# A change to a kernel

A Trainium2 kernel in raw Bass. Each change is traced through the code before it is run; then its result is given, and at the end why.

## The inputs

From the reference program:

~~~python
D_MODEL = 1024
BATCH = 1
SEQ = 1024
DEPTH = 1
DSA_HEADS = D_MODEL // 128
DSA_HEAD_DIM = 64
DSA_LATENT = D_MODEL // 8
IDX_HEADS = 4
IDX_DIM = 32
TOPK_MAX = 256
DIFF_HEADS = D_MODEL // 256
DIFF_QK_DIM = 64
DIFF_V_DIM = 2 * DIFF_QK_DIM
DSA_OUT = DSA_HEADS * DSA_HEAD_DIM
DIFF_OUT = DIFF_HEADS * DIFF_V_DIM
MIX_WIDTH = DSA_OUT + DIFF_OUT
IN_SPLITS = (DSA_HEADS * DSA_HEAD_DIM,
             DSA_LATENT,
             IDX_HEADS * IDX_DIM,
             IDX_DIM,
             IDX_HEADS,
             DIFF_HEADS * 2 * DIFF_QK_DIM,
             DIFF_HEADS * 2 * DIFF_QK_DIM,
             DIFF_HEADS * DIFF_V_DIM)
IN_WIDTH = sum(IN_SPLITS)
Q_BLOCK = 128
N_GROUPS = 4
EXPERTS_PER_GROUP = 8
N_EXPERTS = N_GROUPS * EXPERTS_PER_GROUP
EXPERT_TOPK = 2
D_EXPERT = D_MODEL // 4
EPS = 1e-6
kernel_name = "hybrid_dsa_diffattn_hmoe_block"
_drawn_inputs = setup_inputs
def setup_inputs(seed: int = 0) -> dict:
    key = jax.random.key(seed)
    ks = jax.random.split(key, 26)
    f32 = jnp.float32
    D = D_MODEL
    def nrm(k, shape, std):
        return jax.random.normal(k, shape, f32) * std
    def gain(k, shape):
        return 1.0 + 0.05 * jax.random.normal(k, shape, f32)
    return {
        "x": nrm(ks[0], (BATCH, SEQ, D), 1.0),
        "c": nrm(ks[1], (BATCH, D), 1.0),
        "w_ada": nrm(ks[2], (DEPTH, D, 6 * D), 0.5 * D ** -0.5),
        "b_ada": nrm(ks[3], (DEPTH, 6 * D), 0.02),
        "g_attn": gain(ks[4], (DEPTH, D)),
        "w_in": nrm(ks[5], (DEPTH, D, IN_WIDTH), D ** -0.5),
        "g_kv": gain(ks[6], (DEPTH, DSA_LATENT)),
        "w_uk": nrm(ks[7], (DEPTH, DSA_HEADS, DSA_LATENT, DSA_HEAD_DIM), DSA_LATENT ** -0.5),
        "w_uv": nrm(ks[8], (DEPTH, DSA_HEADS, DSA_LATENT, DSA_HEAD_DIM), DSA_LATENT ** -0.5),
        "lam_q1": nrm(ks[9], (DEPTH, DIFF_QK_DIM), 0.1),
        "lam_k1": nrm(ks[10], (DEPTH, DIFF_QK_DIM), 0.1),
        "lam_q2": nrm(ks[11], (DEPTH, DIFF_QK_DIM), 0.1),
        "lam_k2": nrm(ks[12], (DEPTH, DIFF_QK_DIM), 0.1),
        "g_sub": gain(ks[13], (DEPTH, DIFF_V_DIM)),
        "w_out": nrm(ks[14], (DEPTH, MIX_WIDTH, D), MIX_WIDTH ** -0.5),
        "g_moe": gain(ks[15], (DEPTH, D)),
        "w_group": nrm(ks[16], (DEPTH, D, N_GROUPS), D ** -0.5),
        "b_group": nrm(ks[17], (DEPTH, N_GROUPS), 0.01),
        "w_router": nrm(ks[18], (DEPTH, D, N_EXPERTS), D ** -0.5),
        "b_router": nrm(ks[19], (DEPTH, N_EXPERTS), 0.01),
        "w_gate": nrm(ks[20], (DEPTH, N_EXPERTS, D, D_EXPERT), D ** -0.5),
        "w_up": nrm(ks[21], (DEPTH, N_EXPERTS, D, D_EXPERT), D ** -0.5),
        "w_down": nrm(ks[22], (DEPTH, N_EXPERTS, D_EXPERT, D), D_EXPERT ** -0.5),
        "g_final": gain(ks[23], (D,)),
    }
def setup_inputs(seed=0):
    import zlib
    import numpy as np
    out = dict(_drawn_inputs(seed))
    spreads = {}
    factors = {'g_kv': 7.386,
     'lam_q1': 8.0,
     'lam_k1': 8.0,
     'lam_k2': 43.744,
     'g_sub': 5.134,
     'g_moe': 3.457,
     'b_group': 8.0,
     'b_router': 8.0,
     'lam_q2': 8.0}
    for name, (base, spread) in spreads.items():
        noise = np.random.default_rng([zlib.crc32(name.encode()), seed]).standard_normal(out[name].shape)
        drawn = base * np.exp(spread * noise) if base else spread * noise
        out[name] = __import__('jax').numpy.asarray(drawn.astype(out[name].dtype))
    for name, factor in factors.items():
        out[name] = (out[name] * factor).astype(out[name].dtype)
    return out
~~~

## The kernel

This version passes the check below. Parts that the changes do not touch are left out, as marked.

~~~python
import math
from contextlib import ExitStack
import concourse.bass as bass
from concourse import mybir
F32 = mybir.dt.float32
I32 = mybir.dt.int32
U32 = mybir.dt.uint32
BF16 = mybir.dt.bfloat16
ALU = mybir.AluOpType
ACT = mybir.ActivationFunctionType
AX_X = mybir.AxisListType.X
P = 128
BANK = 512
# ... lines 14 to 37 left out
def hybrid_layer(nc, x, c, w_ada, b_ada, g_attn, w_in, g_kv, w_uk, w_uv, lam_q1, lam_k1, lam_q2, lam_k2,
                 g_sub, w_out, g_moe, w_group, b_group, w_router, b_router, w_gate, w_up, w_down, g_final, out):
    _, S, D = x.shape
    T = S // P
    KC = D // P
    _, NH, LAT, DH = w_uk.shape
# ... lines 44 to 46 left out
    NE = w_router.shape[2]
    EPG = NE // NG
    NR = NG + NE
# ... lines 50 to 56 left out
    NDIFF = DIFF // DV
    TOPK = min(256, S // 4)
    T0 = TOPK // P
    EPS = 1e-6
    LAM0 = 0.8 - 0.6 * math.exp(0.0)
    NEG = -1e30
# ... lines 63 to 69 stand in the diff
    NOV = 30
    SPILLED = 6
    EARLY = 4
    IN_X = 2
    CHUNKS = [a for a in SEQ for _ in range(CAPS[a])]
    NSTEP = len(CHUNKS) // 4
    NT = NSTEP + NOV
# ... lines 77 to 82 left out
    UNITS = 4
# ... lines 84 to 92 left out
    parts, last_use = [], {}
# ... lines 94 to 116 left out
    y_dram = nc.dram_tensor("expert_rows", [2 * S, D], F32, kind="Internal").ap()
    ctx = ExitStack()
    with ctx:
        def sb(name, shape, dt=F32):
            return ctx.enter_context(nc.sbuf_tensor(name, shape, dt))
        def sem(name):
            return ctx.enter_context(nc.semaphore(name))
# ... lines 124 to 136 left out
        HT = sb("HT", [P, KC, S])
        QKV = sb("QKV", [P, 6 * 4096])
        X = sb("X", [P, 8192])
        SC = sb("SC", [P, SCW])
        BIAS = sb("BIAS", [P, 3, S])
        W7 = sb("W7", [P, 4 * S])
        R = sb("R", [P, S])
        ident = sb("ident", [P, P])
        ones = sb("ones", [P, P])
        earlier = sb("earlier", [P, P])
# ... lines 147 to 160 left out
        cact32 = sb("cact32", [P, KC, 32])
# ... lines 162 to 165 left out
        ss = sb("ss", [P, 4 * T])
# ... lines 167 to 171 left out
        wgr = sb("wgr", [P, KC, NR])
# ... lines 173 to 182 left out
        logits = sb("logits", [P, T, NR])
# ... lines 184 to 190 left out
        ovi = sb("ovi", [P, NOV + 2], I32)
        PS = ctx.enter_context(nc.psum_tensor("PS", [P, 8, BANK], F32))
# ... lines 193 to 196 left out
        lst, dst_rows = (SC[:, 4 * S + NT * i:4 * S + NT * (i + 1)].bitcast(I32) for i in range(2))
# ... lines 198 to 205 left out
        XT = X[:, :].rearrange("p (t d) -> p t d", t=T)
# ... lines 207 to 217 left out
        HF = HT[:, :, :].rearrange("p k n -> p (k n)")
# ... lines 219 to 253 left out
        ranked, rank_ps, rank_read, runs = sem("ranked"), sem("rank_ps"), sem("rank_read"), sem("runs")
# ... lines 255 to 258 left out
        lam_ready, lam_exp, op_sb = sem("lam_ready"), sem("lam_exp"), sem("op_sb")
        cols_ps, cols_sb, cexp_done, cact_done = sem("cols_ps"), sem("cols_sb"), sem("cexp_done"), sem("cact_done")
        sq_done, rstd_done, xn_done = sem("sq_done"), sem("rstd_done"), sem("xn_done")
        rstd_lat, rstd_x2, rstd_out = 3, 3, 3 + T
# ... lines 263 to 274 left out
        dchain, sel_done = sem("dchain"), sem("sel_done")
# ... lines 276 to 280 left out
        act_in = sem("act_in")
# ... lines 282 to 287 left out
        oh_done, route_done = sem("oh_done"), sem("route_done")
        gu_in = [sem(f"gu_in{i}") for i in range(GUS)]
        dn_in = [sem(f"dn_in{i}") for i in range(DNS)]
        xg_in = [sem(f"xg_in{i}") for i in range(2)]
        y_out = [sem(f"y_out{i}") for i in range(2)]
# ... lines 293 to 299 stand in the diff
                 QKV[:, 12288:16384], SC[:, 0:4096]]
        dn_at = [QKV[:, 4096:6144], QKV[:, 10240:12288], QKV[:, 18432:20480], QKV[:, 16384:18432], X[:, 4096:6144],
                 X[:, 6144:8192], BIAS[:, 0:2, :].rearrange("p a n -> p (a n)")]
# ... lines 303 to 321 stand in the diff
        pairs = lat_v[:, 256:512]
        ovc = lat_v[:, 256:256 + 5 * NE].rearrange("p (a e) -> p a e", e=NE)
        chosen, tally = (BIAS[:, 0, T * NE * i:T * NE * (i + 1)].rearrange("p (t e) -> p t e", t=T) for i in range(2))
        em, fell, gk = BIAS[:, 0, 512:512 + NE], BIAS[:, 0, 544:544 + NE], BIAS[:, 0, 576:576 + NG]
        past_row, slot_row = BIAS[:, 0, 640:768], BIAS[:, 0, 768:896]
        iota_last, iota_128, iota_1 = gkv[:, :], gsub[:, 0:NOV + 1], gsub[:, 64:64 + NOV]
# ... lines 328 to 330 left out
        low_tok, high_tok = by_slot(R[:, 0:8 * NSTEP], NSTEP), by_slot(R[:, 160:160 + 16 * NSTEP], 2 * NSTEP)
# ... lines 332 to 337 left out
        weight_is = R[:, 160:160 + 24 * NSTEP].bitcast(BF16).rearrange("p (k t a n) -> p k t a n", k=2, t=T, a=3)
# ... lines 339 to 346 left out
        def gate_up_load(sp, e, b, halves=(0, 1)):
# ... lines 348 to 353 left out
        passed, tables_set = sem("passed"), sem("tables_set")
# ... lines 355 to 360 stand in the diff
            eng.sem_inc(passed, 1)
        block = ctx.enter_context(nc.Block())
        @block.sync
        def _(sp):
            sp.dma_start(vrows[0:MODC, :], b_ada[0, 0:2 * D].rearrange("(j p) -> j p", p=P)).then_inc(vec_in, 16)
            for i, v in enumerate((c, g_attn)):
# ... lines 367 to 379 left out
            def b_load(r):
                sp.dma_start(brow[:, r % 2, :], b_ada[:, BANK * (4 + r):BANK * (5 + r)]).then_inc(b_in[r % 2], 16)
# ... lines 382 to 408 left out
            for r in range(NROW):
# ... lines 410 to 413 left out
                sp.dma_start(mod_dram[:, BANK * r:BANK * (r + 1)], mrow[r % 4]).then_inc(row_out[r % 4], 16)
# ... lines 415 to 419 left out
            for i in range(4, HALVES // 2):
# ... lines 421 to 426 stand in the diff
                sp.wait_ge(row_out[i], 4 * NROW)
            for i, src in enumerate((mod_dram[0, D:2 * D], mod_dram[0, 2 * D:3 * D], g_moe[0])):
# ... lines 429 to 431 left out
            sp.dma_start(gate_row, mod_dram[:, 0:D].partition_broadcast(P).rearrange("p o n -> p (o n)")
                         ).then_inc(vec_in, 16)
            sp.wait_ge(pv_done, GROUPS[NA])
            for t in range(T):
                sp.dma_start(XT[:, t, :], x_d[t]).then_inc(x_in[min(t, 1)], 16)
# ... lines 437 to 444 left out
            for t in range(SPILLED):
# ... lines 446 to 449 left out
                elif t == EARLY + 1:
# ... lines 451 to 453 left out
                    sp.wait_ge(op_sb, 2 * EARLY)
# ... lines 455 to 470 left out
            sp.wait_ge(route_done, 1)
# ... lines 472 to 476 left out
            sp.wait_ge(sel_ps, 5)
# ... lines 478 to 483 stand in the diff
                    for w in freed(n, GUS):
                        gate_up_load(sp, expert_of(w), w % GUS)
                if n >= 1:
# ... lines 487 to 492 stand in the diff
                e = sp.value_load(ovi[0:1, bass.ds(j, 1)], min_val=0, max_val=NE - 1)
                gate_up_load(sp, e, b)
                down_load(sp, e, b)
            with sp.If(n_ov > 0):
# ... lines 497 to 500 left out
                with sp.Fori(0, NOV // 2) as i:
                    for b in range(2):
                        with sp.If(n_ov > 2 * i + b):
                            sp.wait_ge(y_sb, 4 * i + 2 * (NSTEP + b + 1))
# ... lines 505 to 518 stand in the diff
            link = Chain(pool, pchain)
            pool.memset(ident[:, :], 0.0).then_inc(pchain, 1)
            pool.memset(earlier[:, :], 1.0).then_inc(pchain, 1)
            link.n = 2
            pool.wait_ge(pchain, 2)
            pool.affine_select(out=ident[:, :], in_=ident[:, :], compare_op=ALU.not_equal, fill=1.0, base=0,
                               pattern=[[-1, P]], channel_multiplier=1).then_inc(consts, 1)
            pool.memset(ones[:, :], 1.0).then_inc(consts, 1)
            pool.affine_select(out=earlier[:, :], in_=earlier[:, :], compare_op=ALU.is_ge, fill=0.0, base=-1,
                               pattern=[[1, P]], channel_multiplier=-1).then_inc(consts, 1)
            pool.memset(neghalf[:, :], -0.5).then_inc(consts, 1)
            pool.memset(part32[:, :], 1.0 / 32).then_inc(consts, 1)
            for odd, step in enumerate((1, -1)):
                pool.iota(iota_p[:, :].rearrange("p (g q o s) -> p q g o s", g=2, q=2, o=8)[:, odd],
                          pattern=[[2 * ROWS, 2], [step, 8], [8, 4]], base=(ROWS + 7) * odd, channel_multiplier=0,
                          allow_small_or_imprecise_dtypes=True).then_inc(consts, 1)
            pool.iota(tok1[:, :], pattern=[[0, 1]], base=1, channel_multiplier=1,
                      allow_small_or_imprecise_dtypes=True).then_inc(consts, 1)
            pool.iota(first_tok[:, :], pattern=[[S, 2], [P, T]], base=0, channel_multiplier=0,
                      allow_small_or_imprecise_dtypes=True).then_inc(consts, 1)
            pool.iota(iota_t[:, :], pattern=[[1, NT]], base=0, channel_multiplier=0,
                      allow_small_or_imprecise_dtypes=True).then_inc(consts, 1)
            pool.iota(tok[:, :], pattern=[[P, T]], base=0, channel_multiplier=1,
                      allow_small_or_imprecise_dtypes=True).then_inc(consts, 1)
            link(pool.iota(R[:, :], pattern=[[1, S]], base=P - S, channel_multiplier=-1,
                           allow_small_or_imprecise_dtypes=True))
            pool.affine_select(out=R[:, :], in_=R[:, :], compare_op=ALU.is_ge, fill=NEG, base=S - P,
                               pattern=[[-1, S]], channel_multiplier=1).then_inc(consts, 1)
            def rstd(col, n, width, scale=1.0):
                link(pool.tensor_scalar(ss[:, col:col + n], ss[:, col:col + n], 1.0 / width, EPS, ALU.mult, ALU.add))
                return pool.tensor_tensor(ss[:, col:col + n], ss[:, col:col + n], neghalf[:, 0:n], ALU.pow)
            for half in range(2):
                pool.wait_ge(sq_done, T // 2 * (half + 1))
                rstd(T // 2 * half, T // 2, D).then_inc(rstd_done, 1)
            pool.wait_ge(w_in_out, 16)
            pool.tensor_copy(WD[:, :, 0:LAT], WI[:, :, 0:LAT]).then_inc(wcopy, 1)
            pool.tensor_copy(WD[:, :, LAT:LAT + IH], WI[:, :, NIDX - IH:NIDX]).then_inc(wcopy, 1)
# ... lines 556 to 561 stand in the diff
                pool.wait_ge(ix_acc, IH * (i + 1))
                diag = SC[:, sc_off[t] + P * t:sc_off[t] + P * (t + 1)]
                pool.affine_select(out=diag, in_=diag, compare_op=ALU.is_ge, fill=LOW, base=0,
                                   pattern=[[-1, P]], channel_multiplier=1).then_inc(ix_mask, 1)
# ... lines 566 to 586 left out
            for t in range(T):
                pool.wait_ge(x2_sq, t + 1)
                rstd(2 * T + t, 1, D).then_inc(rstd_done, 1)
            def gather(n):
                if n >= 2:
                    pool.wait_ge(t_ps, n - 1)
                if n >= HELD:
                    m = n - HELD
                    pool.wait_ge(y_out[m % 2], 16 * (m // 2 + 1))
                pool.indirect_dma_start(out=held[n % HELD], out_offset=None, in_=h2_dram,
                                        in_offset=bass.IndirectOffsetOnAxis(ap=lst[:, n:n + 1].bitcast(U32), axis=0),
                                        bounds_check=S - 1, oob_is_err=False).then_inc(xg_in[n % 2], 16)
            def scatter(n):
# ... lines 600 to 606 stand in the diff
                pool.tensor_copy(idx[:, b:b + 1], lst[:, bass.ds(n, 1)]).then_inc(idx_done, 1)
                pool.tensor_copy(idx[:, b + 2:b + 3], dst_rows[:, bass.ds(n, 1)]).then_inc(idx_done, 1)
# ... lines 609 to 612 left out
                pool.indirect_dma_start(out=held[ob], out_offset=None, in_=h2_dram,
                                        in_offset=bass.IndirectOffsetOnAxis(ap=idx[:, b:b + 1].bitcast(U32), axis=0),
                                        bounds_check=S - 1, oob_is_err=False).then_inc(xg_in[ob], 16)
                pool.wait_ge(y_sb, 4 * i + 2 * (NSTEP + b + 1))
                settle(pool)
# ... lines 618 to 630 stand in the diff
                scatter(n)
            n_ov = pool.value_load(ovi[0:1, NOV:NOV + 1], min_val=0, max_val=NOV)
# ... lines 633 to 650 stand in the diff
        def _(act):
            act.wait_ge(cols_sb, 1)
            act.activation(cexp[:, :], cols[:, MODC:MODC + KC], ACT.Exp, scale=-1.0).then_inc(cexp_done, 1)
            for t in range(T):
# ... lines 655 to 657 left out
                act.activation(BIAS[:, 2, :], XT[:, t, :], ACT.Square, accum_out=ss[:, t:t + 1]).then_inc(sq_done, 1)
            for g in range(2 * KC):
                half, j = g // KC, g % KC
                if g not in xt_on_dve:
                    act.wait_ge(xt_ps, g + 1)
                    act.activation(HT[:, j, BANK * half:BANK * (half + 1)], PS[:, g % 4, :], ACT.Copy).then_inc(xt_act, 1)
# ... lines 664 to 669 left out
            act.dma_start(wuk[:, :, :], w_uk[0].rearrange("h c d -> c h d")).then_inc(act_in, 16)
            act.dma_start(wuv[:, :, :], w_uv[0].rearrange("h c d -> c h d")).then_inc(act_in, 16)
# ... lines 672 to 692 left out
            def keep_projected(p):
# ... lines 694 to 699 left out
                if slab < UNITS:
                    scale = qscale[:, slab:slab + 1]
                else:
                    scale = DH ** -0.5 * 2.0 ** (8 * (slab - UNITS + 1) // NDIFF) if slab < 2 * UNITS else 1.0
# ... lines 704 to 825 left out
            def ev_t(e, b):
# ... lines 827 to 829 left out
                for c_ in range(KC // 2):
                    at = slice(P * c_, P * (c_ + 1))
                    end = act.activation(hgT[b][:, at], PS[:, 0, at], ACT.Identity, bias=modc[:, 0, c_:c_ + 1],
                                         scale=gm[:, c_:c_ + 1])
# ... lines 834 to 853 left out
            act.wait_ge(route_done, 2)
            n_ov = act.value_load(ovi[0:1, NOV:NOV + 1], min_val=0, max_val=NOV)
            with act.If(n_ov > 0):
                with act.Fori(0, NOV // 2) as i:
                    for b in range(2):
                        with act.If(n_ov > 2 * i + b):
                            n = 2 * i + (NSTEP + b)
                            ev_t(n, over(b))
# ... lines 862 to 878 stand in the diff
            link = Chain(dve, dchain)
# ... lines 880 to 886 left out
            dve.tensor_copy(cact32[:, :, :], cact[:, :].unsqueeze(2).to_broadcast([P, KC, 32])).then_inc(cact_done, 1)
            dve.wait_ge(consts, 12)
            link(dve.tensor_reduce(fold[:, 0:ID], ident[:, :].rearrange("p (g n) -> p n g", g=4), AX_X, ALU.add))
            dve.tensor_copy(fold[:, ID:P].rearrange("p (g n) -> p g n", g=3),
                            fold[:, 0:ID].unsqueeze(1).to_broadcast([P, 3, ID])).then_inc(fold_done, 1)
            for u in range(UNITS):
                for m in range(2):
                    dve.memset(qscale[DH * m:DH * (m + 1), u:u + 1], DH ** -0.5 * 2.0 ** (8 * (2 * u + m + 1) // NH)
                               ).then_inc(dchain, 1)
            link.n += 2 * UNITS
            link(dve.tensor_scalar(cols[:, KC:2 * KC], cols[:, KC:2 * KC], 1.0, None, ALU.add))
            for t in range(T):
                dve.wait_ge(rstd_done, t // (T // 2) + 1)
                dve.tensor_scalar(XT[:, t, :], XT[:, t, :], ss[:, t:t + 1], None, ALU.mult).then_inc(xn_done, 1)
            def ada_sums(b, count):
# ... lines 902 to 906 left out
                dve.sem_inc(count, 1)
# ... lines 908 to 1169 left out
            def one_hots(chain, q0, n, tiles, slots, cols, got, rows, ready):
                reach, counted, row = cols
# ... lines 1172 to 1227 left out
            for t in range(T + 1):
                if t < T:
                    for h in range(2):
# ... lines 1231 to 1241 left out
                        if n < 2 * EARLY:
                            dve.tensor_tensor(proj[:, h, :], PS[:, n % 4, :], gate_row[:, part], ALU.mult
                                              ).then_inc(op_sb, 1)
                        else:
                            dve.wait_ge(out_row_in, 16)
                            by_block = lambda a: a.rearrange("p (k n) -> p k n", n=P)
                            dve.tensor_tensor(by_block(proj[:, h, :]), by_block(PS[:, n % 4, :]),
                                              gate_late[:, KC // 2 * h:KC // 2 * (h + 1), :], ALU.mult).then_inc(op_sb, 1)
                        dve.wait_ge(op_sb, n + 1)
# ... lines 1251 to 1254 left out
                        ins = dve.tensor_tensor(XT[:, t, part], proj[:, h, :], XT[:, t, part], ALU.add)
# ... lines 1256 to 1258 left out
                        dve.wait_ge(wgr_ready, 2)
                    route(t - 1)
# ... lines 1261 to 1283 stand in the diff
                link(dve.reciprocal(pg, pg))
                link(dve.tensor_scalar(w1, e2, 1.0, None, ALU.add))
# ... lines 1286 to 1288 left out
                root = ss[:, 2 * T:2 * T + T]
# ... lines 1290 to 1298 left out
            def spread_weights(low, tiles, out_):
                for a in range(3):
                    end = dve.scalar_tensor_tensor(out=out_[:, :, :, a, :], in0=low, scalar=0.0,
                                                   in1=weight_part[a].unsqueeze(3).to_broadcast([P, 2, T, tiles]),
                                                   op0=ALU.is_gt, op1=ALU.mult)
                    end.then_inc(weights_at, 1)
# ... lines 1305 to 1307 left out
            def place_overflow():
# ... lines 1309 to 1325 left out
                dve.tensor_scalar(lst[:, NSTEP:NT], PS[:, 3, 0:NOV], -1.0, None, ALU.add).then_inc(ov_list, 1)
                dve.tensor_scalar(dst_rows[:, NSTEP:NT], PS[:, 3, NOV:2 * NOV], -1.0, None, ALU.add).then_inc(ov_chain, 1)
# ... lines 1328 to 1333 left out
                dve.sem_inc(ov_list, 1)
# ... lines 1335 to 1339 left out
            def ev_y(e, buf, weight, is_first, counted):
                for h in range(2):
# ... lines 1342 to 1346 left out
                    dve.scalar_tensor_tensor(out=held[buf][:, part], in0=held[buf][:, part], scalar=is_first,
                                             in1=PS[:, 5 + h, :], op0=ALU.mult, op1=ALU.add).then_inc(y_sb, 1)
            def ev_t(e, b):
# ... lines 1350 to 1354 left out
                    end = dve.tensor_scalar(hgT[b][:, P * c_:P * (c_ + 1)], PS[:, 1, at], gm[:, c_:c_ + 1],
                                            modc[:, 0, c_:c_ + 1], ALU.mult, ALU.add)
# ... lines 1357 to 1369 stand in the diff
                if n + 2 < NSTEP:
                    ev_t(n + 2, n % 2)
# ... lines 1372 to 1382 stand in the diff
                        with dve.If(n_ov > 2 * i + b):
                            ev_t(2 * i + (NSTEP + b), over(b))
                            ev_hid(2 * i + (NSTEP + b), over(b), 6 * i + 3 * (NSTEP + b))
# ... lines 1386 to 1415 stand in the diff
            pe.wait_ge(consts, 12)
            pe.wait_ge(vec_in, 16 * 3)
            nv = MODC + 2 * KC
            pe.transpose(PS[:, 6, 0:nv], vrows, ident[0:nv, 0:nv]).then_inc(cols_ps, 1)
            def turn_x(half, js):
                pe.wait_ge(xn_done, 4 * half + 4)
                for j in js:
                    g = KC * half + j
                    if g >= 4 and g - 4 in xt_on_dve:
                        pe.wait_ge(xt_dve, xt_on_dve.index(g - 4) + 1)
# ... lines 1426 to 1678 left out
            def choose(q):
# ... lines 1680 to 1686 left out
                pe.matmul(at, earlier[:, :], chosen[:, q, :], start=(q == 0), stop=True).then_inc(rank_ps, 1)
# ... lines 1688 to 1697 left out
            def send_places():
                pe.wait_ge(op_sb, 2 * EARLY + 2)
                pe.wait_ge(ranked, 2)
                pe.matmul(PS[:, 1, 0:NE], tok[0:NE, 0:1].to_broadcast([NE, P]), place[:, 4 + NE:4 + 2 * NE], start=True,
                          stop=True).then_inc(sel_ps, 1)
                for i in range(2):
                    pe.wait_ge(ranked, 3 + i)
                    end = pe.matmul(PS[:, 0, NE * i:NE * (i + 1)], place[:, 2 + i:3 + i].to_broadcast([NE, P]),
                                     ident[0:NE, 0:NE], start=True, stop=True)
# ... lines 1707 to 1713 stand in the diff
                if t == 0:
                    pe.wait_ge(cols_sb, 2)
                    pe.wait_ge(wgr_in, 32)
                    for j in range(KC):
                        end = pe.matmul(PS[:, 7, 0:NR], mcol[:, j:j + 1].to_broadcast([P, P]), wgr[:, j, :],
                                         start=(j == 0), stop=(j == KC - 1))
                    end.then_inc(cols_ps, 1)
                if 1 <= t <= T:
                    q = t - 1
                    pe.wait_ge(x2_half, 2 * q + 2)
                    for h in range(2):
                        if q:
                            pe.wait_ge(h2T_sb, 2 * (q - 1) + h + 1)
                        for i in range(4):
# ... lines 1728 to 1733 stand in the diff
                    if t == EARLY + 1:
                        pe.wait_ge(runs, EARLY)
# ... lines 1736 to 1742 left out
                if 1 <= t <= T:
# ... lines 1744 to 1748 left out
                    for j in range(KC):
                        end = pe.matmul(PS[:, 6, 0:NR], h2T[:, q % 2, P * j:P * (j + 1)],
                                         wgr[:, j, :], start=(j == 0), stop=(j == KC - 1))
                    end.then_inc(lg_ps, 1)
                if t >= T:
                    choose(t - 2)
                if t == T:
# ... lines 1756 to 1762 stand in the diff
            keep_warm(6)
            pe.wait_ge(oh_done, 12)
            list_tokens(2, EARLY + 2, T, NSTEP, row_is, low_tok, high_tok, first=False).then_inc(sel_ps, 1)
            keep_warm(14)
            pe.wait_ge(route_done, 1)
# ... lines 1768 to 1775 left out
            def gate_up(e, b, parts, arrived):
                pe.wait_ge(t_sb, 2 * e + 2)
                for w, count in arrived:
                    pe.wait_ge(gu_in[w], 2 * count)
# ... lines 1780 to 1820 left out
            list_weights(6, 0, NSTEP, row_is, weight_is).then_inc(sel_ps, 1)
# ... lines 1822 to 1830 left out
            pe.wait_ge(route_done, 2)
            n_ov = pe.value_load(ovi[0:1, NOV:NOV + 1], min_val=0, max_val=NOV)
            with pe.If(n_ov > 0):
# ... lines 1834 to 1836 left out
                list_weights(3, 2 * NOV, NOV, ov_row_is, ov_weight_is).then_inc(sel_ps, 1)
                with pe.Fori(0, NOV // 2) as i:
                    for b in range(2):
                        with pe.If(n_ov > 2 * i + b):
# ... lines 1841 to 1843 left out
                            gate_up(n, over(b), [(b, 0, 4)], [(b, came(GUS))])
                            turn_hidden(n, over(b))
                            down_proj(n, over(b), [(b, 0, 4)], [(b, came(DNS))])
            def add_into(i, stationary, rows, start, stop):
                for h in range(2):
# ... lines 1849 to 1858 stand in the diff
    import numpy as _np
    import concourse.bacc as _bacc
# ... lines 1861 to 1873 left out
~~~

## The check

Each version is built for the chip and then run in the instruction-level simulator with its race detector on. The run must end, and the outputs must be finite and agree with the reference within bounds. A version can fail by a data race, a semaphore race, a deadlock, NaN or inf, wrong values, a read of memory that it has not written, or a refusal by the build. The simulator fills memory that was never written with NaN and refuses most reads of bytes that still belong to an earlier tile.

## Change 1, to the kernel above

~~~diff
--- before.py
+++ after.py
@@ -63,7 +63,7 @@
     LOW = -3.0e38
     FIXED = 0
     CAPS = [10, 5, 4, 4, 4, 4] + [3] * 7 + [2] * 9 + [1] * 10
-    SEQ = [25, 26, 5, 23, 3, 12, 31, 14, 29, 20, 0, 7, 9, 16, 17, 6, 27, 4, 28, 19, 21, 8, 13, 11, 18, 30, 1, 10, 2, 24, 22, 15]
+    SEQ = [10, 22, 30, 15, 24, 7, 0, 31, 18, 27, 9, 21, 29, 16, 12, 20, 19, 6, 14, 11, 5, 28, 17, 23, 3, 1, 8, 2, 25, 26, 13, 4]
     ROWS = 32
     GUS = 7
     DNS = 7
@@ -293,7 +293,8 @@
         idx_done, t_ps, t_sb, gu_ps, sg_done, hid_done, ht_ps, ht_sb, dn_ps, y_sb, rows_out = (
             sem(n) for n in ("idx_done", "t_ps", "t_sb", "gu_ps", "sg_done", "hid_done", "ht_ps",
                              "ht_sb", "dn_ps", "y_sb", "rows_out"))
-        yg_in = [sem(f"yg_in{i}") for i in range(T)]
+        yg_in = [sem(f"yg_in{i}") for i in range(4)]
+        yg_ahead, yg_again, marked, y_last = sem("yg_ahead"), sem("yg_again"), sem("marked"), sem("y_last")
         cb_done, fin_sq, fin_done, fin_out, mix_ps = (
             sem(n) for n in ("cb_done", "fin_sq", "fin_done", "fin_out", "mix_ps"))
         gu_at = [QKV[:, 0:4096], QKV[:, 6144:10240], QKV[:, 20480:24576], W7[:, :], X[:, 0:4096],
@@ -303,19 +304,36 @@
         WGU = [w.rearrange("p (g c n) -> p c g n", g=2, c=KC) for w in gu_at]
         WDN = [w.rearrange("p (c n) -> p c n", c=2) for w in dn_at]
         HELD = 5
-        held = [HF[:, a:a + 1024] for a in (0, 1024, 7168, 4096, 5120)]
+        held = [HF[:, a:a + 1024] for a in (7168, 0, 1024, 4096, 5120)]
         hgT = [HF[:, 2048 + 1024 * i:3072 + 1024 * i] for i in range(2)]
         sg = [HF[:, 6144 + 256 * i:6400 + 256 * i] for i in range(2)]
         hh_done, x2_half = sem("hh_done"), sem("x2_half")
         hidT = [HF[:, 6656 + 256 * i:6912 + 256 * i] for i in range(2)]
-        gfin = BIAS[:, 2, :]
-        mixed = (0, 2, 4, 6)
+        gfin = HF[:, 3072:3072 + D]
+        AHEAD, NLATE = 4, 3
+        LATE = NSTEP - NLATE
+        read = (4, 5, 6, 7)
+        last = (0, 1, 4, 5, 2, 6, 3, 7)
+        summed = (0, 1, 4, 5, 2, 6, 3, 7)
+        squared = HF[:, 6144:6144 + D]
+        wgr_room = wgr[:, :, :].rearrange("p k n -> p (k n)")
+        cact_room = cact32[:, :, :].rearrange("p k n -> p (k n)")
+        mark_room = [BIAS[:, 2, P * i:P * (i + 1)] for i in range(1, 8)] + [wgr_room[:, P * i:P * (i + 1)] for i in range(2)]
+        mark_room += [cact_room[:, 0:P], earlier[:, :], BIAS[:, 2, 0:P]]
+        marks = [mark_room[NLATE * i:NLATE * (i + 1)] for i in range(AHEAD)]
+        zero_rows = W7[:, D:2 * D]
+        iota_tok = BIAS[:, 2, 0:P]
+        late_tok = logits[:, :, :].rearrange("p t n -> p (t n)")[:, 2 * NT + 5 * T + NLATE:2 * NT + 5 * T + NLATE * (1 + AHEAD)].rearrange(
+            "p (i j) -> p i j", j=NLATE)
+        late_dst = logits[:, :, :].rearrange("p t n -> p (t n)")[:, 2 * NT + 5 * T:2 * NT + 5 * T + NLATE]
         logit_room = logits[:, :, :].rearrange("p t n -> p (t n)")
         row_weight, row_first = logit_room[:, 0:NT], logit_room[:, NT:2 * NT]
         weight_part = [logit_room[:, 2 * NT + T * a:2 * NT + T * (a + 1)].bitcast(BF16).rearrange("p (k t) -> p k t", k=2)
                        for a in range(3)]
         weight_rest = logit_room[:, 2 * NT + 3 * T:2 * NT + 5 * T].rearrange("p (k t) -> p k t", k=2)
-        yg = [[QKV[:, D * (2 * i + k):D * (2 * i + k + 1)] for k in range(2)] for i in range(T)]
+        assert max(last_use[25], last_use[26]) < LATE and GUS == 7 and DNS == 7
+        yg_home = [X[:, 2048 * i:2048 * (i + 1)] for i in range(4)] + [QKV[:, 2048 * i:2048 * (i + 1)] for i in range(4)]
+        yg = [[a[:, D * k:D * (k + 1)] for k in range(2)] for a in yg_home]
         pick = wuk[:, :, :].rearrange("p h d -> p (h d)").rearrange("p (k t e) -> p k t e", k=2, t=T)
         lat_v = wuv[:, :, :].rearrange("p h d -> p (h d)")
         rank_sb = lat_v[:, 0:T * NE].rearrange("p (t e) -> p t e", t=T)
@@ -355,6 +373,8 @@
         weights_at = sem("weights_at")
         def over(b):
             return (NSTEP + b) % 2
+        def scattered(b):
+            return len(range(b, LATE, 2))
         def uses(b):
             return len(range(b, NSTEP, 2))
         def settle(eng):
@@ -421,6 +441,11 @@
                 slab_load(i)
             sp.dma_start(wgr[:, :, 0:NG], w_group[0].rearrange("(j p) n -> p j n", p=P)).then_inc(wgr_in, 16)
             sp.dma_start(wgr[:, :, NG:NR], w_router[0].rearrange("(j p) n -> p j n", p=P)).then_inc(wgr_in, 16)
+            sp.wait_ge(tables_set, 2 * NE + 1)
+            for t in range(AHEAD):
+                for k in range(2):
+                    row = S * k + P * t
+                    sp.dma_start(y_dram[row:row + P, :], zero_rows).then_inc(yg_ahead, 16)
             sp.wait_ge(qk_done, NA)
             sp.dma_start(wo, w_out[0].rearrange("(k p) n -> p k n", p=P)).then_inc(w_in_out, 16)
             for i in range(4):
@@ -478,6 +503,10 @@
             sp.dma_start(out_row, mod_dram[:, 3 * D:4 * D].partition_broadcast(P).rearrange("p o n -> p (o n)")
                          ).then_inc(out_row_in, 16)
             down_load(sp, expert_of(6), 6)
+            def expert_rows(t, landed):
+                for k in range(2):
+                    row = S * k + P * t
+                    sp.dma_start(yg[t][k], y_dram[row:row + P, :]).then_inc(landed, 16)
             for n in range(NSTEP + 1):
                 if n < NSTEP:
                     sp.wait_ge(gu_ps, n + 1)
@@ -487,6 +516,11 @@
                     sp.wait_ge(dn_ps, 2 * n)
                     for w in freed(n - 1, DNS):
                         down_load(sp, expert_of(w), w % DNS)
+                    if n == LATE:
+                        for b in range(2):
+                            sp.wait_ge(y_out[b], 16 * scattered(b))
+                        for t in range(AHEAD):
+                            expert_rows(t, yg_in[t])
             sp.wait_ge(route_done, 2)
             n_ov = sp.value_load(ovi[0:1, NOV:NOV + 1], min_val=0, max_val=NOV)
             def overflow_load(j, b):
@@ -505,14 +539,17 @@
                             settle(sp)
                             with sp.If(n_ov > 2 * i + (b + 2)):
                                 overflow_load(2 * i + (b + 2), b)
+                sp.wait_ge(rows_out, 1)
+                sp.wait_ge(marked, NLATE * AHEAD + AHEAD)
+                for t in range(AHEAD):
+                    expert_rows(t, yg_again)
+            sp.wait_ge(marked, NLATE * AHEAD + AHEAD)
             sp.wait_ge(rows_out, 1)
-            for t in range(T):
-                for k in range(2):
-                    row = S * k + P * t
-                    sp.dma_start(yg[t][k], y_dram[row:row + P, :]).then_inc(yg_in[t], 16)
-            for t in range(T):
-                sp.wait_ge(fin_done, t + 1)
-                sp.dma_start(out[0, P * t:P * (t + 1), :], XT[:, t, :]).then_inc(fin_out, 16)
+            for i, t in enumerate(read):
+                expert_rows(t, yg_in[i])
+            for i, t in enumerate(last):
+                sp.wait_ge(fin_done, i + 1)
+                sp.dma_start(out[0, P * t:P * (t + 1), :], yg[t][0]).then_inc(fin_out, 16)
             sp.wait_ge(fin_out, 16 * T)
         @block.gpsimd
         def _(pool):
@@ -556,6 +593,7 @@
             for a in range(NE):
                 pool.memset(tables[:, 0, a:a + 1], float(ROWS * CAPS[a])).then_inc(tables_set, 1)
                 pool.memset(tables[:, 1, a:a + 1], float(ROWS * CHUNKS.index(a))).then_inc(tables_set, 1)
+            pool.memset(zero_rows, 0.0).then_inc(tables_set, 1)
             pool.wait_ge(lat_sq, T)
             rstd(T, T, LAT).then_inc(rstd_done, 1)
             for i, t in enumerate(sel_tiles):
@@ -600,7 +638,8 @@
                 pool.wait_ge(y_sb, 2 * n + 2)
                 pool.indirect_dma_start(out=y_dram, out_offset=bass.IndirectOffsetOnAxis(
                                             ap=dst_rows[:, n:n + 1].bitcast(U32), axis=0), in_=held[n % HELD], in_offset=None,
-                                        bounds_check=2 * S - 1, oob_is_err=False).then_inc(y_out[n % 2], 16)
+                                        bounds_check=2 * S - 1, oob_is_err=False
+                                        ).then_inc(y_out[n % 2] if n < LATE else y_last, 16)
             def overflow_rows(n, i, b):
                 ob = over(b)
                 pool.wait_ge(t_ps, n - 1)
@@ -618,13 +657,16 @@
                 pool.indirect_dma_start(out=y_dram, out_offset=bass.IndirectOffsetOnAxis(
                                             ap=idx[:, b + 2:b + 3].bitcast(U32), axis=0), in_=held[ob], in_offset=None,
                                         bounds_check=2 * S - 1, oob_is_err=False).then_inc(y_out[ob], 16)
-                pool.wait_ge(y_out[ob], i * 16 + 16 * (uses(ob) + 1))
+                pool.wait_ge(y_out[ob], i * 16 + 16 * (scattered(ob) + 1))
             pool.wait_ge(route_done, 1)
             for i in range(2):
                 pool.wait_ge(h2_out[i], 16 * (T // 2))
             for n in range(4):
                 gather(n)
+            pool.iota(iota_tok, pattern=[[1, P]], base=1, channel_multiplier=0,
+                      allow_small_or_imprecise_dtypes=True).then_inc(tables_set, 1)
             pool.wait_ge(route_done, 2)
+            pool.wait_ge(yg_ahead, 32 * AHEAD)
             for n in range(NSTEP):
                 if n + 4 < NSTEP:
                     gather(n + 4)
@@ -633,18 +675,20 @@
             with pool.If(n_ov > 0):
                 pool.wait_ge(ov_list, 2)
                 for b in range(2):
-                    pool.wait_ge(y_out[b], 16 * uses(b))
+                    pool.wait_ge(y_out[b], 16 * scattered(b))
+                pool.wait_ge(y_last, 16 * NLATE)
                 with pool.Fori(0, NOV // 2) as i:
                     for b in range(2):
                         with pool.If(n_ov > 2 * i + b):
                             overflow_rows(2 * i + (NSTEP + b), i, b)
                             settle(pool)
             for b in range(2):
-                pool.wait_ge(y_out[b], 16 * uses(b))
+                pool.wait_ge(y_out[b], 16 * scattered(b))
+            pool.wait_ge(y_last, 16 * NLATE)
             pool.sem_inc(rows_out, 1)
-            for t in range(T):
+            for i, t in enumerate(last):
                 mean = ss[:, 3 * T + t:3 * T + t + 1]
-                pool.wait_ge(fin_sq, t + 1)
+                pool.wait_ge(fin_sq, i + 1)
                 link(pool.tensor_tensor(mean, mean, eps_row[:, t:t + 1], ALU.add))
                 pool.tensor_tensor(mean, mean, neghalf[:, 0:1], ALU.pow).then_inc(rstd_done, 1)
         @block.scalar
@@ -862,17 +906,12 @@
                             ev_sg(n, over(b))
                             ev_h(n, over(b))
             act.dma_start(gfin, g_final.partition_broadcast(P)).then_inc(act_in, 16)
-            for t in range(T):
-                if t in mixed:
-                    i = mixed.index(t)
-                    act.wait_ge(mix_ps, i + 1)
-                    whole = PS[:, 2 * i:2 * i + 2, :].rearrange("p a n -> p (a n)")
-                else:
-                    act.wait_ge(cb_done, t // 2 + 1)
-                    whole = XT[:, t, :]
-                if t:
-                    act.wait_ge(fin_sq, t)
-                act.activation(HF[:, 0:D], whole, ACT.Square, scale=D ** -0.5,
+            for n, t in enumerate(last):
+                act.wait_ge(cb_done, summed.index(t) + 1)
+                whole = yg[t][0]
+                if n:
+                    act.wait_ge(fin_sq, n)
+                act.activation(squared, whole, ACT.Square, scale=D ** -0.5,
                                accum_out=ss[:, 3 * T + t:3 * T + t + 1]).then_inc(fin_sq, 1)
         @block.vector
         def _(dve):
@@ -1261,23 +1300,9 @@
             place_tokens(EARLY + 2, 2)
             dve.wait_ge(sel_ps, 4)
             dve.tensor_scalar(lst[:, 0:NSTEP], PS[:, 2, 0:NSTEP], -1.0, None, ALU.add).then_inc(route_done, 1)
-            dve.tensor_scalar(dst_rows[:, 0:NSTEP], PS[:, 2, NSTEP:2 * NSTEP], -1.0, None, ALU.add).then_inc(dchain, 1)
-            link.n += 1
             dve.tensor_tensor(gx[:, :, :], logits[:, :, 0:NG], vg.unsqueeze(2).to_broadcast([P, T, NG]), ALU.subtract
                               ).then_inc(e2_in, 1)
             dve.tensor_tensor(e2, v2, v1, ALU.subtract).then_inc(e2_in, 1)
-            dve.wait_ge(rank_ps, T + 1)
-            dve.memset(zeros, 0.0).then_inc(dchain, 1)
-            link.n += 1
-            link(dve.tensor_copy(rank_sb, rank))
-            link(dve.scalar_tensor_tensor(out=ni, in0=count, scalar=float(P - 1), in1=cap, op0=ALU.add,
-                                          op1=ALU.subtract))
-            link(dve.tensor_scalar(ni, ni, 7, None, ALU.arith_shift_right))
-            link(dve.tensor_scalar(n_over, ni, 0.0, None, ALU.max))
-            link(dve.tensor_tensor_scan(ov_end, zeros, n_over, 0.0, ALU.add, ALU.add))
-            link(dve.tensor_tensor(ov_base, ov_end, n_over, ALU.subtract))
-            link(dve.tensor_copy(ovi[:, NOV:NOV + 1], ov_end[:, NE - 1:NE]))
-            dve.sem_inc(route_done, 1)
             def weigh_experts():
                 dve.wait_ge(route_exp, 2)
                 link(dve.tensor_reduce(pg, gx[:, :, :], AX_X, ALU.add))
@@ -1357,13 +1382,36 @@
                 end.then_inc(t_sb, 1)
             dve.wait_ge(modc_set, 1)
             weigh_experts()
+            spread_weights(low_tok, NSTEP, weight_is)
             link(dve.tensor_scalar(row_first[:, 0:NSTEP], PS[:, 2, NSTEP:2 * NSTEP], float(S) + 0.5, None, ALU.is_lt))
-            spread_weights(low_tok, NSTEP, weight_is)
+            dve.tensor_scalar(dst_rows[:, 0:LATE], PS[:, 2, NSTEP:NSTEP + LATE], -1.0, None, ALU.add).then_inc(dchain, 1)
+            link.n += 1
+            link(dve.tensor_scalar(late_dst, PS[:, 2, LATE:NSTEP], P * AHEAD + 0.5, None, ALU.is_ge))
+            link(dve.tensor_tensor(late_dst, late_dst, PS[:, 2, NSTEP + LATE:2 * NSTEP], ALU.mult))
+            link(dve.tensor_scalar(dst_rows[:, LATE:NSTEP], late_dst, -1.0, None, ALU.add))
+            link(dve.tensor_copy(late_tok[:, 0, :], PS[:, 2, LATE:NSTEP]))
+            for i in range(1, AHEAD):
+                link(dve.tensor_scalar(late_tok[:, i, :], PS[:, 2, LATE:NSTEP], float(-P * i), None, ALU.add))
             ev_t(0, 0)
+            dve.wait_ge(rank_ps, T + 1)
+            dve.memset(zeros, 0.0).then_inc(dchain, 1)
+            link.n += 1
+            link(dve.tensor_copy(rank_sb, rank))
+            link(dve.scalar_tensor_tensor(out=ni, in0=count, scalar=float(P - 1), in1=cap, op0=ALU.add,
+                                          op1=ALU.subtract))
+            link(dve.tensor_scalar(ni, ni, 7, None, ALU.arith_shift_right))
+            link(dve.tensor_scalar(n_over, ni, 0.0, None, ALU.max))
+            link(dve.tensor_tensor_scan(ov_end, zeros, n_over, 0.0, ALU.add, ALU.add))
+            link(dve.tensor_tensor(ov_base, ov_end, n_over, ALU.subtract))
+            link(dve.tensor_copy(ovi[:, NOV:NOV + 1], ov_end[:, NE - 1:NE]))
+            dve.sem_inc(route_done, 1)
             dve.wait_ge(sel_ps, 5)
             link(keep_weights(0, PS[:, 6, 0:3 * NSTEP], NSTEP))
             ev_hid(0, 0, 0)
             ev_t(1, 1)
+            def add_pair(t):
+                dve.wait_ge(yg_in[t], 32)
+                dve.tensor_tensor(yg[t][0], yg[t][0], yg[t][1], ALU.add).then_inc(marked, 1)
             for n in range(NSTEP):
                 if n + 1 < NSTEP:
                     ev_hid(n + 1, (n + 1) % 2, 3 * n + 1)
@@ -1372,11 +1420,21 @@
                 if n == 0:
                     dve.wait_ge(out_row_in, 32)
                 ev_y(n, n % HELD, row_weight[:, n:n + 1], row_first[:, n:n + 1], 3 * n + (2 if n + 1 < NSTEP else 1))
+                if n == 3:
+                    dve.wait_ge(tables_set, 2 * NE + 2)
+                if 3 <= n < 3 + NLATE * AHEAD:
+                    i, j = divmod(n - 3, NLATE)
+                    dve.tensor_scalar(marks[i][j], iota_tok, late_tok[:, i, j:j + 1], None, ALU.is_equal).then_inc(marked, 1)
+                if n == NSTEP - 2:
+                    add_pair(0)
+            for t in range(1, AHEAD):
+                add_pair(t)
             dve.wait_ge(route_done, 2)
             n_ov = dve.value_load(ovi[0:1, NOV:NOV + 1], min_val=0, max_val=NOV)
             with dve.If(n_ov > 0):
                 for b in range(2):
-                    dve.wait_ge(y_out[b], 16 * uses(b))
+                    dve.wait_ge(y_out[b], 16 * scattered(b))
+                dve.wait_ge(y_last, 16 * NLATE)
                 place_overflow()
                 with dve.Fori(0, NOV // 2) as i:
                     for b in range(2):
@@ -1386,30 +1444,41 @@
                             dve.wait_ge(idx_done, 8 * i + 4 * (b + 1))
                             ev_y(2 * i + (NSTEP + b), over(b), ov_scale[:, b:b + 1], ov_scale[:, b + 2:b + 3],
                                  6 * i + 3 * (NSTEP + b) + 1)
-            dve.wait_ge(act_in, 48)
+                dve.wait_ge(yg_again, 32 * AHEAD)
+                for t in range(AHEAD):
+                    dve.tensor_tensor(yg[t][0], yg[t][0], yg[t][1], ALU.add).then_inc(yg_again, 1)
+                dve.wait_ge(yg_again, 33 * AHEAD)
+            dve.wait_ge(marked, NLATE * AHEAD + AHEAD)
+            dve.sem_inc(marked, 1)
+            def mix(t):
+                dve.wait_ge(mix_ps, t + 1)
+                dve.wait_ge(marked, NLATE * AHEAD + t + 1)
+                dve.tensor_tensor(yg[t][0], yg[t][0], PS[:, 2 * t:2 * t + 2, :].rearrange("p a n -> p (a n)"),
+                                  ALU.add).then_inc(cb_done, 1)
             def combine(t):
                 y1, y2 = yg[t]
-                dve.wait_ge(yg_in[t], 32)
-                dve.tensor_tensor(XT[:, t, :], y1, y2, ALU.add).then_inc(cb_done, 1)
+                dve.wait_ge(yg_in[read.index(t)], 64)
+                dve.tensor_tensor(y1, y1, y2, ALU.add).then_inc(cb_done, 1)
             def finish(t):
-                whole = XT[:, t, :]
-                if t in mixed:
-                    i = mixed.index(t)
-                    whole = PS[:, 2 * i:2 * i + 2, :].rearrange("p a n -> p (a n)")
-                dve.wait_ge(rstd_done, rstd_out + t + 1)
-                dve.scalar_tensor_tensor(out=XT[:, t, :], in0=whole, scalar=ss[:, 3 * T + t:3 * T + t + 1], in1=gfin,
+                dve.wait_ge(rstd_done, rstd_out + last.index(t) + 1)
+                dve.scalar_tensor_tensor(out=yg[t][0], in0=yg[t][0], scalar=ss[:, 3 * T + t:3 * T + t + 1], in1=gfin,
                                          op0=ALU.mult, op1=ALU.mult).then_inc(fin_done, 1)
-            combine(1)
+            mix(0)
+            dve.wait_ge(act_in, 48)
             finish(0)
-            combine(3)
+            mix(1)
+            combine(4)
             finish(1)
+            combine(5)
+            finish(4)
+            mix(2)
+            finish(5)
+            combine(6)
+            mix(3)
             finish(2)
-            combine(5)
-            finish(3)
-            finish(4)
-            finish(5)
             combine(7)
             finish(6)
+            finish(3)
             finish(7)
         @block.tensor
         def _(pe):
@@ -1707,7 +1776,8 @@
                 end.then_inc(sel_ps, 1)
             def keep_warm(n):
                 for _ in range(n):
-                    pe.matmul(PS[:, 3, 0:2 * P], ident[:, :], HT[:, KC - 1, BANK:BANK + 2 * P], start=True, stop=True)
+                    pe.matmul(PS[:, 3, 0:2 * P].rearrange("p (a n) -> p a n", a=2), ident[:, :],
+                              ident[:, :].unsqueeze(1).to_broadcast([P, 2, P]), start=True, stop=True)
             for t in range(T + 2):
                 if t < T:
                     project_out(2 * t)
@@ -1728,6 +1798,9 @@
                             end = pe.transpose(PS[:, 4 + h, P * i:P * (i + 1)],
                                                 XT[:, q, P * (4 * h + i):P * (4 * h + i + 1)], ident[:, :])
                         end.then_inc(h2T_ps, 1)
+                    if t == T:
+                        pe.wait_ge(op_sb, 2 * T)
+                        keep_warm(2)
                 if 2 <= t < T:
                     if t != EARLY + 2:
                         choose(t - 2)
@@ -1756,7 +1829,7 @@
                     pe.wait_ge(op_sb, 2 * T)
                     pe.wait_ge(oh_done, 8)
                     list_tokens(2, 0, EARLY + 2, NSTEP, row_is, low_tok, high_tok, last=False)
-                    keep_warm(5)
+                    keep_warm(8)
             pe.wait_ge(runs, T)
             pe.wait_ge(rank_read, 3)
             pe.matmul(PS[:, 7, T * NE:(T + 1) * NE], ones[:, :], tally[:, T - 1, :], start=True, stop=True).then_inc(rank_ps, 1)
@@ -1849,10 +1922,14 @@
                     end = pe.matmul(PS[:, 2 * i + h, :], stationary, rows[:, BANK * h:BANK * (h + 1)], start=start,
                                      stop=stop)
                 return end
-            for i, t in enumerate(mixed):
-                pe.wait_ge(yg_in[t], 32)
-                add_into(i, ident[:, :], yg[t][0], True, False)
-                add_into(i, ident[:, :], yg[t][1], False, True).then_inc(mix_ps, 1)
+            for i in range(AHEAD):
+                if i == 2:
+                    pe.wait_ge(marked, NLATE * AHEAD + AHEAD + 1)
+                for j in range(NLATE):
+                    pe.wait_ge(marked, NLATE * i + j + 1)
+                    pe.wait_ge(y_sb, 2 * (LATE + j + 1))
+                    end = add_into(i, marks[i][j], held[(LATE + j) % HELD], j == 0, j == NLATE - 1)
+                end.then_inc(mix_ps, 1)
 _INS = ["x", "c", "w_ada", "b_ada", "g_attn", "w_in", "g_kv", "w_uk", "w_uv", "lam_q1", "lam_k1", "lam_q2", "lam_k2",
         "g_sub", "w_out", "g_moe", "w_group", "b_group", "w_router", "b_router", "w_gate", "w_up", "w_down", "g_final"]
 def kernel(**inputs):
~~~

### Trace

1. The hunks, in order.
- `SEQ`: a new order of 32 experts.
- Semaphores: `yg_in` drops to four; `yg_ahead`, `yg_again`, `marked`, `y_last` are new.
- Views: `held` is rotated; `gfin` goes to HF 3072:4096, `squared` to HF 6144:7168, the `marks` to BIAS[:,2], wgr, cact32 and earlier, `zero_rows` to W7 1024:2048, `late_tok`/`late_dst` to logits, `yg` to X and QKV.
- sync: eight zero DMAs to y_dram; early reads of tiles 0-3 at `n == LATE`; a second read on overflow; tiles 4-7 last; outputs from `yg[t][0]`.
- gpsimd: a zero memset, an iota, late scatters on `y_last`, new counts, the `last` order.
- scalar: squares in the `last` order.
- vector: `dst_rows` and the overflow count move later; marks, add_pair, mix, combine.
- tensor: keep_warm reads ident; the final matmuls use marks.

2. Constants. CAPS sums to 10+5+16+21+18+10 = 80, so NSTEP = 20, NT = 50, LATE = 17. Each of 0 to 31 appears in SEQ once. Cumulative chunks at position 25 (expert 1, cap 5) run 60 to 64, so its last step is 16; position 26 (expert 8) has 65 to 67, step 16. If `last_use` is keyed by position, as `expert_of(w), w % GUS` suggests, `max(last_use[25], last_use[26]) < LATE` holds. Its definition is left out.

3. Do the early reads land in live weights? Tiles 0-3 fill X 0:8192, which is gate/up slot 4 and down slots 4 and 5. Positions 25%7 = 4 and 26%7 = 5 are the last occupants; 32 and 33 do not exist. At n=17 sync has passed `sp.wait_ge(dn_ps, 2 * n)` = 34, so step 16's down products are finished. Later loads, positions 27 to 31, use slots 6, 0, 1, 2, 3. X is free.

4. Can sync stall there? `y_out[0]` needs 16*9 and `y_out[1]` 16*8, scatters 0 to 16. Scatter 16 needs step 16's ev_y, whose matmuls are done. No load that those need is behind this wait.

5. Could a late scatter hit rows being read? Scatters 17-19 are unordered with the reads. The mask is `late_dst, PS[:, 2, LATE:NSTEP], P * AHEAD + 0.5, None, ALU.is_ge`. Those columns are token numbers plus one, the same ones `lst` takes, not destinations. So both k=0 and k=1 rows of tokens below 512 become 0, then -1, and are skipped by the bounds check. The remaining destinations are in tiles 4-7 of either half; the reads cover rows below 512 and 1024 to 1535. The byte sets are disjoint.

6. Do marks restore exactly what was masked? `late_tok[:, i]` is token+1 minus 128i, compared with iota 1..128. An empty slot gives 0 or negative and matches nothing. Matmul `marks.T @ held` sums slots onto token partitions, both k alike. Steps 17, 18, 19 use held 2, 3, 4 at HF 1024, 4096, 5120; overflow uses held 0 and 1 because `over(b)` = b for NSTEP = 20. The late rows survive. Skipped gathers leave HT's older data, multiplied by zero.

7. Mark storage. Twelve are needed: BIAS[:,2] pieces 1-7, two in wgr (288 columns), one in cact32 (256), earlier, then BIAS[:,2,0:128]. The last is iota_tok itself, overwritten in place at n=14 with the same access pattern and never read again. wgr and cact32 had their matmul uses before the expert steps. `earlier` is read by choose; an overflow use on tensor would be in left-out lines. The iota is awaited with `tables_set, 2 * NE + 2` = 66. Logits: late_tok ends at 140+3+12 = 155 of 288.

8. `marked` by hand: n=3..14 gives 12, add_pair(0) at n=18 gives 13, tiles 1-3 give 16, the sem_inc 17. Matmul waits run 1 to 12, then 17 before i=2, which writes banks 4 and 5. Bank 5 is read by ev_y; value 17 follows `dve.wait_ge(marked, 16)`, whose adds come after ev_y. mix waits `mix_ps` before reading banks 2t, 2t+1. All increments come from vector in order.

9. Semaphore sharing. `yg_in[t]` 32 is waited by add_pair; the second 32 is issued only after `marked` 16. `y_last` is awaited at its full 48. Gathers reach m = 14, below LATE, so `y_out` suffices. Overflow waits use scattered+1 per trip, with `y_last` awaited first. `yg_again` goes to 128, then 132 by four vector adds.

10. Are y_dram rows for tiles 0-3 always written? The zero DMAs fill both halves, and `pool.wait_ge(yg_ahead, 32 * AHEAD)` precedes every scatter. Overflow scatters follow ev_y, which follows add_pair's waits on the first reads; a second read then redoes the sums.

11. Who else touches W7 1024:2048? The memset is awaited by `sp.wait_ge(tables_set, 2 * NE + 1)`. W7 is also gate/up slot 3, loaded later from sync. No printed wait on `yg_ahead` stands between. The Trainium skill's DMA page says a later descriptor's completion implies earlier ones on that engine and queue finished reading, which covers same-queue overwrites on a shared engine only. Uses of W7 during attention are left out. This stays open.

12. Moved count. `dst_rows` is written before `route_done` 2, which the first scatter awaits; gathers need only `lst`. The bank 2 reads precede vector's ev_t(0,0), and gate_up(0) waits `t_sb` 2. But `rank`, read after ev_t(0,0), seems to be in bank 7; whether gate_up writes bank 7 is left out. No cycle: ev_t(0,0) needs gather 0, which needs `route_done` 1.

13. Tail order. mix 0, mix 1, combine 4, 5, mix 2, combine 6, mix 3, combine 7 equals `summed`. Finishes run 0, 1, 4, 5, 2, 6, 3, 7, equal to `last`; gpsimd, scalar and sync use `last` too. gfin covers hgT[1]: scalar loads it after its step-19 work, which follows `gu_ps`. `squared` covers sg and hidT, dead once `cb_done` follows ev_y. Tiles 4-7 land in QKV after `rows_out`, when all weights are spent.

14. keep_warm: the stationary is ident, the moving a step-0 broadcast of ident, 256 columns into bank 3. The added call waits `op_sb, 2 * T`, so the last bank 3 evacuation is done.

15. Weighing. Nothing printed breaks. The riskiest new access is the early y_dram read beside scatters 17-19, closed by the token mask in `late_dst`. The open points are W7's earlier and later users and the bank of `rank`; either would show as a data race. The forecast is a pass.

Verdict before the run: it passes the check (chance of passing: 71 in 100).

### Result

The version passed the check. It also gave the right result on a Trainium2 chip.

## Why change 1 passed

A near version failed with a semaphore race:

~~~text
SemaphoreRace: SP (I-1415) waits for semaphore $243 marked >= 16, which can be met by DVE (I-6429) (incremented it to 13), DVE (I-6439) (incremented it to 14), DVE (I-6441) (incremented it to 15), DVE (I-6443) (incremented it to 16) and also by DVE (I-6429) (incremented it to 13), DVE (I-6439) (incremented it to 14), DVE (I-6441) (incremented it to 15), DVE (I-6619) (incremented it to 17): on hardware the wait may pass after either.
~~~

From that version to this one:

~~~diff
--- before.py
+++ after.py
@@ -1449,4 +1449,5 @@
                     dve.tensor_tensor(yg[t][0], yg[t][0], yg[t][1], ALU.add).then_inc(yg_again, 1)
                 dve.wait_ge(yg_again, 33 * AHEAD)
+            dve.wait_ge(marked, NLATE * AHEAD + AHEAD)
             dve.sem_inc(marked, 1)
             def mix(t):
~~~

The easiest place to break is the count in `marked`. Vector raises it by twelve marks (3 × 4) and four `add_pair` sums to 16, then by a bare `dve.sem_inc(marked, 1)` to 17. Sync waits for `NLATE * AHEAD + AHEAD`, which is 16, and takes it to mean that all four sums are finished.

The near version lacked only `dve.wait_ge(marked, NLATE * AHEAD + AHEAD)` in front of that increment. Its message names the SP wait `marked >= 16`: met by I-6443 taking the count to 16, or by I-6441 at 15 plus I-6619. I-6443 is likely the add of pair 3 and I-6619 the bare increment. The message's rule is that a wait must not be satisfiable through an increment that is ordered neither after the wait nor after the increments that the wait counted. The Trainium skill's PSUM page gives the mechanism: a sequencer instruction waits only for earlier engine instructions to be dispatched, so its increment can fire while one is in flight.

With the line present, the bare increment cannot run below 16, so 16 always means twelve marks and four sums, and 17 comes after. Sync has two waits at 16. Behind the one in the overflow branch it reloads `yg[t]`, but there the bare increment cannot stand in: vector reaches it only after those reloads have raised `yg_again` to `32 * AHEAD`. Behind the one after the branch sync reads tiles 4 to 7 into QKV, while the four sums lie in X. The early reads of `y_dram` are kept apart from the late scatters by the `late_dst` mask.

The trace in hindsight. The forecast was right. Step 8 came nearest: it counted 12, 13, 16, 17 and named the wait at 16 before the increment, but used it to order bank 5 and did not ask whether the increment could stand in for an unfinished add. Step 15 ranked the token mask as the riskiest access.

Step 8 is loose in "whose adds come after ev_y": pair 0 is added at n = 18, before the `ev_y` of n = 19; pairs 1 to 3 follow it. The matmul's `y_sb` wait reaches 40 anyway.

Steps 2, 7, 11 and 12 leaned on left-out lines. The pass shows no race reported in W7 or around `rank`; the chip run adds a right result. Whether the overflow branch was taken is not shown.

To carry over. When a bare `sem_inc` joins a semaphore that engine instructions also raise, check that it is ordered after all earlier increments or after every wait that counts on them, or a lower threshold can be met with one of them still unfinished.
